# A change to a kernel

A Trainium2 kernel in raw Bass for eight cores. Each change is traced through the code before it is run; then its result is given, and at the end why.

## The inputs

From the reference program:

~~~python
D_MODEL = 1024
BATCH = 4
SEQ = 4096
DEPTH = 1
N_MEM = 256
CONV_WIDTH = D_MODEL
CONV_K = 3
POOL_WINDOWS = (2, 4, 8, 16)
POOL_GROUPS = len(POOL_WINDOWS)
POOL_WIDTH = D_MODEL
POOL_GROUP_DIM = POOL_WIDTH // POOL_GROUPS
X_HEADS = 4
X_HEAD_DIM = D_MODEL // X_HEADS
X_WIDTH = X_HEADS * X_HEAD_DIM
N_BRANCH = 3
D_FF = ((8 * D_MODEL // 3 + 255) // 256) * 256
EPS = 1e-6
IN_SPLITS = (CONV_WIDTH, CONV_WIDTH, CONV_WIDTH, POOL_WIDTH, X_WIDTH, D_MODEL, D_MODEL, D_MODEL)
D_IN = sum(IN_SPLITS)
kernel_name = "hybrid_gated_conv_pool_memxattn_block"
def setup_inputs(seed: int = 0) -> dict:
    key = jax.random.key(seed)
    ks = jax.random.split(key, 20)
    f32 = jnp.float32
    L = DEPTH
    def nrm(k, shape, fan_in):
        return jax.random.normal(k, shape, f32) * (fan_in ** -0.5)
    def gain(k, shape):
        return 1.0 + 0.05 * jax.random.normal(k, shape, f32)
    return {
        "x": jax.random.normal(ks[0], (BATCH, SEQ, D_MODEL), f32),
        "mem": jax.random.normal(ks[1], (BATCH, N_MEM, D_MODEL), f32),
        "norm_mix": gain(ks[2], (L, D_MODEL)),
        "w_in": nrm(ks[3], (L, D_MODEL, D_IN), D_MODEL),
        "conv_w": nrm(ks[4], (L, CONV_K, CONV_WIDTH), CONV_K),
        "w_conv_out": nrm(ks[5], (L, CONV_WIDTH, D_MODEL), CONV_WIDTH),
        "w_pool": nrm(ks[6], (L, POOL_GROUPS, POOL_GROUP_DIM, POOL_GROUP_DIM), POOL_GROUP_DIM),
        "pool_scale": gain(ks[7], (L, POOL_WIDTH)),
        "norm_mem": gain(ks[8], (L, D_MODEL)),
        "w_kv": nrm(ks[9], (L, D_MODEL, 2 * X_WIDTH), D_MODEL),
        "w_xattn_out": nrm(ks[10], (L, X_WIDTH, D_MODEL), X_WIDTH),
        "w_out": nrm(ks[11], (L, D_MODEL, D_MODEL), D_MODEL),
        "norm_ffn": gain(ks[12], (L, D_MODEL)),
        "w_gate": nrm(ks[13], (L, D_MODEL, D_FF), D_MODEL),
        "w_up": nrm(ks[14], (L, D_MODEL, D_FF), D_MODEL),
        "w_down": nrm(ks[15], (L, D_FF, D_MODEL), D_FF),
        "norm_final": gain(ks[16], (D_MODEL,)),
    }
~~~

## The kernel

This version passes the check below. Parts that the changes do not touch are left out, as marked.

~~~python
import numpy as np
import concourse.bass as bass
import concourse.mybir as mybir
from concourse.bass_utils import run_bass_kernel_spmd
F32 = mybir.dt.float32
BF16 = mybir.dt.bfloat16
AF = mybir.ActivationFunctionType
ALU = mybir.AluOpType
AX = mybir.AxisListType
P = 128
D = 1024
KC = 8
TM = 1024
HALO = 20
TH = TM + HALO
B3 = TH // 3
TOK0 = 32
HC = TOK0 + TM
NT = TM // P
DIN = 8192
DFF = 2816
NF = DFF // P
NMEM = 256
SW = 2048
RING = 12
EPS = 1e-6
N_CORES = 8
class Plan:
    ENG = ("pe", "act", "dve", "pool", "sp")
    NDS = {"sp": 16, "pool": 8, "act": 4}
    def __init__(self):
        self.ops = {e: [] for e in self.ENG}
        self.cnt = {e: 0 for e in self.ENG}
        self.seen = {e: {} for e in self.ENG}
        self.last_w = {}
        self.readers = {}
        self.dma_n = {"sp": 0, "pool": 0, "act": 0}
        self.dma_uses = {}
    def op(self, eng, fn, reads=(), writes=(), dma=False):
        deps = set()
        for k in reads:
            if k in self.last_w:
                deps.add(self.last_w[k])
        for k in writes:
            if k in self.last_w:
                deps.add(self.last_w[k])
            deps.update(self.readers.get(k, ()))
        if dma:
            i = self.dma_n[eng] % self.NDS[eng]
            self.dma_n[eng] += 1
            semkey = ("dma", eng, i)
            uses = self.dma_uses.get(semkey, 0)
            if uses > 0:
                deps.add((semkey, 16 * uses))
            self.dma_uses[semkey] = uses + 1
            token = (semkey, 16 * (uses + 1))
        else:
            semkey = eng
            self.cnt[eng] += 1
            token = (eng, self.cnt[eng])
        best = {}
        for sk, v in deps:
            if v > best.get(sk, 0):
                best[sk] = v
        waits = []
        for sk, v in best.items():
            if sk == "pe" and eng == "pe":
                continue
            if self.seen[eng].get(sk, 0) >= v:
                continue
            self.seen[eng][sk] = v
            waits.append((sk, v))
        self.ops[eng].append((waits, fn, semkey, 16 if dma else 1))
        for k in reads:
            self.readers.setdefault(k, []).append(token)
        for k in writes:
            self.last_w[k] = token
            self.readers[k] = []
        return token
def build_program():
    nc = bass.Bass("TRN2", target_bir_lowering=False)
    def din(name, shape):
        return nc.dram_tensor(name, list(shape), F32, kind="ExternalInput")
# ... lines 84 to 88 left out
    w_in_d = din("w_in", (DIN // 256, P, SW))
    w_qt_d = din("w_q_t", (4, P, SW))
    w_pt_d = din("w_p_t", (4, P, SW))
    w_co_d = din("w_conv_out", (4, P, SW))
    w_pool_d = din("w_pool", (P, SW))
    w_kv_d = din("w_kv", (8, P, SW))
    w_xo_d = din("w_xattn_out", (4, P, SW))
# ... lines 96 to 98 left out
    out_d = nc.dram_tensor("out", [2 * TM, D], F32, kind="ExternalOutput")
    a_scr = nc.dram_tensor("a_scr", [P, 8 * D], BF16, kind="Internal")
    pc_scr = nc.dram_tensor("pc_scr", [4, P, SW], BF16, kind="Internal")
    vo_scr = nc.dram_tensor("vo_scr", [4, P, SW], BF16, kind="Internal")
    x1_scr = nc.dram_tensor("x1_scr", [2, NT, P, D], F32, kind="Internal")
    def sb(name, shape, dt):
        return nc.alloc_sbuf_tensor(name, list(shape), dt)
    ring = sb("ring", (P, RING, SW), BF16)
    HA = sb("hA", (P, KC, HC), BF16)
    AR = sb("arena", (P, 44 * 1024), BF16)
    def atoms(a0, n):
        return AR[:, a0 * 1024:(a0 + n) * 1024]
    def kA(a0, n=1):
        return [("A", a) for a in range(a0, a0 + n)]
    A_Z, A_P, A_M, A_H, A_X = 0, 8, 16, 24, 32
    zT = atoms(A_Z, 8).rearrange("p (k t) -> p k t", k=8)
    PT = atoms(A_P, 8).rearrange("p (k t) -> p k t", k=8)
    mT = atoms(A_M, 8).rearrange("p (k t) -> p k t", k=8)
    HB = atoms(A_H, 8).rearrange("p (k t) -> p k t", k=8)
    actT = atoms(0, NF).rearrange("p (k t) -> p k t", k=NF)
    wdT = atoms(NF, NF).rearrange("p (k t) -> p k t", k=NF)
    def xb(i):
        return atoms(A_X + 2 * i, 2).bitcast(F32)
    def kX(i):
        return kA(A_X + 2 * i, 2)
    def xs(i):
        return atoms(A_P + 2 * i, 2).bitcast(F32)
    def kXs(i):
        return kA(A_P + 2 * i, 2)
    wpool = atoms(42, 2).rearrange("p (g k n) -> p g k n", g=4, k=2)
    memT = atoms(40, 2).rearrange("p (k t) -> p k t", k=KC)
    VP, VM = (PT, kA(A_P, 8)), (mT, kA(A_M, 8))
    V_A, V_PT, V_M = (VM, VP), (VP, VM), (VM, VP)
    T = [sb("tmp%d" % i, (P, TH), F32) for i in range(7)]
# ... lines 133 to 136 left out
    vT = sb("vT", (P, KC, NMEM), BF16)
    ident = sb("identb", (P, P), BF16)
    small = sb("smallc", (P, 96), F32)
    stat = sb("stat", (P, 96), F32)
# ... lines 141 to 144 left out
    PS = nc.alloc_psum_tensor("ps", [P, 4096], F32)
    plan = Plan()
    st = {"slot": 0, "pb": 0, "stat": 0, "hb": 0, "sm": 0}
    held, slots_held = set(), set()
    def act(fn, reads, writes):
        plan.op("act", fn, reads=reads, writes=writes)
    def dve(fn, reads, writes):
        plan.op("dve", fn, reads=reads, writes=writes)
    def spd(out, in_, reads, writes):
        plan.op("sp", lambda e: e.dma_start(out=out, in_=in_), reads=reads, writes=writes, dma=True)
    def banks(n):
        p = st["pb"]
        while True:
            if p + n > 8:
                p = 0
            if any((p + i) in held for i in range(n)):
                p += 1
                continue
            st["pb"] = (p + n) % 8
            return p
    def kB(b, n):
        return [("B", i) for i in range(b, b + n)]
    def bank(b, n=1):
        return PS[:, b * 512:(b + n) * 512]
    gen = {}
    class Ref:
        def __init__(self, kind, i):
            self.kind, self.i = kind, i
            self.g = gen[(kind, i)] = gen.get((kind, i), 0) + 1
        def key(self):
            assert gen[(self.kind, self.i)] == self.g, (self.kind, self.i)
            return (self.kind, self.i)
    def slot_new():
        while st["slot"] % RING in slots_held:
            st["slot"] += 1
        s = Ref("S", st["slot"] % RING)
        st["slot"] += 1
        return s
    def rg(s, a, b):
        return ring[:, s.key()[1], a:b]
    def slot_load(src, reads=()):
        s = slot_new()
        dst = rg(s, 0, SW)
        plan.op("pool", lambda e: e.dma_start(out=dst, in_=src), reads=list(reads), writes=[s.key()], dma=True)
        return s
    def lw(s, kc, c0):
        return rg(s, kc * 256 + c0, kc * 256 + c0 + P)
    def pe(mms, reads, writes):
        def fn(e):
            ins = None
            for (o, l, r, s0, s1) in mms:
                ins = e.matmul(o, l, r, start=s0, stop=s1)
            return ins
        plan.op("pe", fn, reads=reads, writes=writes)
    class Half:
        def __init__(self, hf):
            self.hf = hf
        def rhs(self, kc, a, n):
            if self.hf == 0:
                return HA[:, kc, TOK0 + a:TOK0 + a + n]
            return HB[:, kc, a:a + n]
        def keys(self, a, n):
            t0, t1 = a // P, (a + n - 1) // P
            if self.hf == 0:
                return [("HA", t + 1) for t in range(max(t0, 0), t1 + 1)] + ([("HA", 0)] if a < 0 else [])
            return kA(A_H, 8)
    H0, H1 = Half(0), Half(1)
    FIRST = ((0, HALO + 3 * P), (HALO + 3 * P, 3 * P), (HALO + 6 * P, 2 * P))
    kHA = [("HA", t) for t in range(NT + 1)]
    class Unit:
        def __init__(self, w, slot, src, halo=False):
            self.w, self.slot = w, slot
            self.src = src
            self.halo = halo
            self.n = 3 if halo else 2
            self.early = False
            self.b = banks(self.n)
        def block(self, i):
            off, step = FIRST[i]
            a = off - HALO
            rhs, keys = self.src
            o = PS[:, (self.b + i) * 512:(self.b + i) * 512 + step]
            pe([(o, self.w(kc), rhs(kc, a, step), kc == 0, kc == KC - 1) for kc in range(KC)],
               [self.slot.key()] + keys(a, step), kB(self.b + i, 1))
# ... lines 229 to 239 left out
        def ps(self):
            if self.halo:
                return bank(self.b, 3).rearrange("p (n c) -> p n c", n=3)[:, :, 0:B3]
            return bank(self.b, 2)
        def keys(self):
            return kB(self.b, self.n)
    def like(ap, unit):
        if unit.halo:
            return ap.rearrange("p (n c) -> p n c", n=3)
        return ap
    def proj(slot, jj, H, halo=False):
        return Unit(lambda kc: lw(slot, kc, jj * P), slot, (H.rhs, H.keys), halo)
    def fixed(slot, jj, view, keylist):
        return Unit(lambda kc: lw(slot, kc, jj * P), slot,
                    ((lambda kc, a, n: view[:, kc, a:a + n]), (lambda a, n: keylist)))
    def next_hb():
        b = Ref("hb", st["hb"] % 4)
        st["hb"] += 1
        return b
    def hbt(b):
        return hb[b.key()[1]]
    def cols(n):
        c = st["stat"] % 32
        if c + n > 32:
            st["stat"] += 32 - c
            c = 0
        st["stat"] += n
        return c
    def sq(src, keys, c, rows=P):
        b = next_hb()
        junk = hbt(b)[:rows, :]
        act(lambda e: e.activation(out=junk, in_=src, func=AF.Square, accum_out=stat[:rows, c:c + 1]),
            keys, [b.key(), ("st", c)])
        return b
    def rstd(c, n, rows=P):
        sd, rs = stat[:rows, 32 + c:32 + c + n], stat[:rows, 64 + c:64 + c + n]
        act(lambda e: e.activation(out=sd, in_=stat[:rows, c:c + n], func=AF.Sqrt, bias=EPS, scale=1.0 / D),
            [("st", c + i) for i in range(n)], [("st", 32 + c + i) for i in range(n)])
        dve(lambda e: e.reciprocal(out=rs, in_=sd), [("st", 32 + c + i) for i in range(n)],
            [("st", 64 + c + i) for i in range(n)])
    def scale(dst, dkeys, src, skeys, c, gi, rows=P):
        dve(lambda e: e.scalar_tensor_tensor(out=dst, in0=src, scalar=stat[:rows, 64 + c:65 + c], in1=gBs[gi][:rows, :],
                                             op0=ALU.mult, op1=ALU.mult),
            skeys + [("st", 64 + c), ("gB", gi)], dkeys)
    def trans_pe(b, rows=P, bk=None):
        bk = banks(1) if bk is None else bk
        pt = bank(bk).bitcast(BF16).rearrange("p (k t) -> p k t", k=8)
        src = hbt(b)
        def fn(e):
            ins = None
            for kc in range(KC):
                ins = e.transpose(pt[:, kc, 0:rows], src[:rows, kc * P:(kc + 1) * P], ident[:rows, :rows])
            return ins
        plan.op("pe", fn, reads=[b.key(), ("ident",)], writes=kB(bk, 1))
        return pt[:, :, 0:rows], kB(bk, 1)
    def evac(pt, dst, dkeys, on_dve):
        if on_dve:
            dve(lambda e: e.tensor_copy(out=dst, in_=pt[0]), pt[1], dkeys)
        else:
            act(lambda e: e.activation(out=dst, in_=pt[0], func=AF.Copy), pt[1], dkeys)
    def transpose(b, dst, dkeys, rows=P, on_dve=False):
        evac(trans_pe(b, rows), dst, dkeys, on_dve)
    def dma_transpose(b, dst, dkeys):
        src = hbt(b)
        plan.op("sp", lambda e: e.dma_start_transpose(out=dst, in_=src[:, :]), reads=[b.key()], writes=dkeys, dma=True)
    def load_gain(gi, which):
        spd(gBs[gi][:, :], gains_d[which], [], [("gB", gi)])
    def cw(j, k):
        return small[:, j * 3 + k: j * 3 + k + 1]
    def pscale(j):
        return small[:, 24 + j: 25 + j]
    def invc(g):
        return small[:, 32 + g * 16: 32 + (g + 1) * 16]
    def conv_a(j, u, tb):
        act(lambda e: e.activation(out=like(T[tb][:, (0 if u.halo else HALO):TH], u), in_=u.ps(), func=AF.Copy),
            u.keys(), [("T", tb)])
# ... lines 316 to 323 left out
            dve(lambda e: e.tensor_copy(out=pst[:, j, :], in_=pp[:, TH - 2:TH]), [("T", 1)], [("pst", j)])
# ... lines 325 to 330 left out
    def conv_c(j, u):
        if u.early:
            act(lambda e: e.activation(out=T[4][:, 0:TM], in_=u.ps(), func=AF.Copy), u.keys(), [("T", 4)])
            dve(lambda e: e.tensor_tensor(out=zT[:, j, :], in0=T[4][:, 0:TM], in1=T[2][:, 0:TM], op=ALU.mult),
                [("T", 4), ("T", 2)], kA(A_Z + j))
            return
        dve(lambda e: e.tensor_tensor(out=zT[:, j, :], in0=u.ps(), in1=T[2][:, 0:TM], op=ALU.mult),
            u.keys() + [("T", 2)], kA(A_Z + j))
# ... lines 339 to 350 left out
        ek = [("T", 5 + q % 2)]
# ... lines 352 to 359 left out
    class Soft:
        def __init__(self, c, ex, ek):
            self.c, self.ex, self.ek = c, ex, ek
        def finish(self):
# ... lines 364 to 373 left out
    def score_t(hf, hbi, i):
        dma_transpose(hbi, V_PT[hf][0][:, :, i * P:(i + 1) * P], V_PT[hf][1])
    def merge_chunk(hf, H, j, S, hook):
# ... lines 377 to 382 left out
        act(lambda e, u=u: e.activation(out=sa[:, 0:TM], in_=u.ps(), func=AF.Sigmoid), u.keys(), [("T", 0)])
# ... lines 384 to 396 left out
        act(lambda e, u=u: e.activation(out=sp_[:, 0:TM], in_=u.ps(), func=AF.Sigmoid), u.keys(), [("T", 1)])
        src, sk, k = up, 4, 1
# ... lines 399 to 420 left out
        act(lambda e, u=u: e.activation(out=sx[:, 0:TM], in_=u.ps(), func=AF.Sigmoid), u.keys(), [("T", 2)])
# ... lines 422 to 425 left out
        dve(lambda e: e.tensor_tensor(out=V_M[hf][0][:, j, :], in0=mm_[:, 0:TM], in1=sx[:, 0:TM], op=ALU.add),
            [("T", 3), ("T", 2)], V_M[hf][1][j:j + 1])
    def kv_proj(slots, dst, key, mid=None):
        for hlf in range(2):
            b = banks(2)
            mms = []
            for q in range(4):
                s, jj = slots[(hlf * 4 + q) // 2], q % 2
                for kc in range(KC):
                    mms.append((PS[:, b * 512 + q * 256:b * 512 + (q + 1) * 256], lw(s, kc, jj * P), memT[:, kc, :],
                                kc == 0, kc == KC - 1))
            pe(mms, [s.key() for s in slots[2 * hlf:2 * hlf + 2]] + kA(40, 2), kB(b, 2))
            act(lambda e, b=b, hlf=hlf: e.activation(
                out=dst[:, hlf * 4:(hlf + 1) * 4, :].rearrange("p k t -> p (k t)"), in_=bank(b, 2), func=AF.Copy),
                kB(b, 2), [(key,)])
            if hlf == 0 and mid:
                mid()
    def a_fold(slots, between):
        n = 0
        for h in range(4):
            s = slots[h]
            for hlf in range(2):
                b = banks(2)
                mms = []
                for q in range(4):
                    kc = hlf * 4 + q
                    for dc in range(2):
                        mms.append((PS[:, b * 512 + q * 256:b * 512 + (q + 1) * 256],
                                    rg(s, dc * D + kc * P, dc * D + (kc + 1) * P), kT[:, 2 * h + dc, :],
                                    dc == 0, dc == 1))
                pe(mms, [s.key(), ("kT",)], kB(b, 2))
                o = mT[:, hlf * 4:(hlf + 1) * 4, h * 256:(h + 1) * 256]
                i = bank(b, 2).rearrange("p (k m) -> p k m", k=4)
                wr = kA(A_M + hlf * 4, 4)
                if n % 2 == 0:
                    act(lambda e, o=o, i=i: e.activation(out=o, in_=i, func=AF.Copy, scale=1.0 / 16.0), kB(b, 2), wr)
                else:
                    dve(lambda e, o=o, i=i: e.tensor_scalar(out=o, in0=i, scalar1=1.0 / 16.0, scalar2=None, op0=ALU.mult),
                        kB(b, 2), wr)
                if n in between:
                    between[n]()
                n += 1
        spd(a_scr.ap(), atoms(A_M, 8), kA(A_M, 8), [("a_scr",)])
    def fold_piece(g, sPT, sXO, dst, which, hlf):
        b = banks(2)
        mms = []
        for q in range(4):
            kc = hlf * 4 + q
            o = PS[:, b * 512 + q * 256:b * 512 + (q + 1) * 256]
            for c2 in range(2):
                if which == 0:
                    l, r = rg(sPT, c2 * D + kc * P, c2 * D + (kc + 1) * P), wpool[:, g, c2, :]
                else:
                    h, mc = kc // 2, kc % 2
                    l = vT[:, 2 * h + c2, mc * P:(mc + 1) * P]
                    r = rg(sXO, (2 * h + c2) * 256, (2 * h + c2 + 1) * 256)
                mms.append((o, l, r, c2 == 0, c2 == 1))
        pe(mms, ([sPT.key()] + kA(42, 2)) if which == 0 else [sXO.key(), ("vT",)], kB(b, 2))
        o = rg(dst, hlf * 1024, (hlf + 1) * 1024)
        if hlf == 0:
            act(lambda e: e.activation(out=o, in_=bank(b, 2), func=AF.Copy), kB(b, 2), [dst.key()])
        else:
            dve(lambda e: e.tensor_copy(out=o, in_=bank(b, 2)), kB(b, 2), [dst.key()])
            scr, key = (pc_scr, "pc_scr") if which == 0 else (vo_scr, "vo_scr")
            spd(scr[g], rg(dst, 0, SW), [dst.key()], [(key, g)])
    def fold_g(g, sPT, sXO):
        out = (slot_new(), slot_new())
        for which in range(2):
            for hlf in range(2):
                fold_piece(g, sPT, sXO, out[which], which, hlf)
        return out
    def o_load(hf, i):
        q = i % 4
        r0 = HALO + hf * TM + i * P
        spd(xb(q), x_d[r0:r0 + P, :], [], kX(q))
    def o_tile(hf, i, sO):
        q = i % 4
        b = banks(2)
        mms = []
        for nb in range(2):
            for kc in range(KC):
                s = sO[nb * 2 + kc // 4]
                mms.append((bank(b + nb), V_M[hf][0][:, kc, i * P:(i + 1) * P], rg(s, (kc % 4) * 512, (kc % 4 + 1) * 512),
                            kc == 0, kc == KC - 1))
        pe(mms, [s.key() for s in sO] + V_M[hf][1], kB(b, 2))
        dve(lambda e: e.tensor_tensor(out=xb(q), in0=bank(b, 2), in1=xb(q), op=ALU.add), kB(b, 2) + kX(q), kX(q))
        spd(x1_scr[hf, i], xb(q), kX(q), [("x1s", hf, i)])
    class Norm:
        def __init__(self, src, skeys, then=None):
            self.c = cols(1)
            self.src, self.skeys, self.then = src, skeys, then
            self.b = sq(src, skeys, self.c)
            c = self.c
            act(lambda e: e.activation(out=stat[:, 32 + c:33 + c], in_=stat[:, c:c + 1], func=AF.Sqrt, bias=EPS,
                                       scale=1.0 / D), [("st", c)], [("st", 32 + c)])
        def finish(self):
            c = self.c
            dve(lambda e: e.reciprocal(out=stat[:, 64 + c:65 + c], in_=stat[:, 32 + c:33 + c]), [("st", 32 + c)],
                [("st", 64 + c)])
            scale(hbt(self.b)[:, :], [self.b.key()], self.src, self.skeys, c, 0)
            if self.then:
                self.then()
            return self.b
    class Pipe:
        def __init__(self, begin, end):
            self.begin, self.end = begin, end
            self.a, self.b = [], []
        def step(self, i=None):
            if self.b:
                self.end(*self.b.pop(0))
            if self.a:
                o, k = self.a.pop(0)
                self.b.append((o.finish(), k))
            if i is not None:
                self.a.append((self.begin(i), i))
    def c_trans(b, i, on_dve=False):
        dma_transpose(b, HA[:, :, TOK0 + i * P:TOK0 + (i + 1) * P], [("HA", i + 1)])
    xq = {}
    def x_view(tk, kh, p):
        t0 = TOK0 + tk * 512 + p * P
        return HA[:, kh * 4:(kh + 1) * 4, t0:t0 + P]
    def x_slots():
        for n in ("11+22", "21+22", "11+12"):
            xq[n] = slot_new()
            slots_held.add(xq[n].key()[1])
    def x_sums(p):
        x11, x12, x21, x22 = x_view(0, 0, p), x_view(0, 1, p), x_view(1, 0, p), x_view(1, 1, p)
        lo, hi = [("HA", p + 1)], [("HA", p + 5)]
        def dst(n):
            return ring[:, xq[n].key()[1], :].rearrange("p (k t) -> p k t", k=4)[:, :, p * P:(p + 1) * P]
        def tt(o, i0, i1, op, rd, wr):
            dve(lambda e: e.tensor_tensor(out=o, in0=i0, in1=i1, op=op), rd, wr)
        tt(dst("11+22"), x11, x22, ALU.add, lo + hi, [xq["11+22"].key()])
        tt(dst("11+12"), x11, x12, ALU.add, lo, [xq["11+12"].key()])
        n2 = dst("21+22")
        dve(lambda e: e.scalar_tensor_tensor(out=n2, in0=x21, scalar=-1.0, in1=x22, op0=ALU.mult, op1=ALU.subtract),
            hi, [xq["21+22"].key()])
        tt(x12, x12, x22, ALU.subtract, lo + hi, lo)
        tt(x21, x21, x11, ALU.subtract, lo + hi, hi)
    wx = [kT[:, :, :].rearrange("p k t -> p (k t)"), vT[:, :, :].rearrange("p k t -> p (k t)")]
    wxk = [[("kT",)], [("vT",)]]
    def w_sums(c, s):
        e_, ek = wx[c % 2], wxk[c % 2]
        sk = [s.key()]
        w = rg(s, 0, SW)
        pairs = w.rearrange("p (a b) -> p a b", a=2)
        w11, w22 = rg(s, 0, 512), rg(s, 1536, 2048)
        quads = w.rearrange("p (a b) -> p a b", a=4)
        mid = rg(s, 512, 1536).rearrange("p (a b) -> p a b", a=2)
        dve(lambda e: e.tensor_tensor(out=e_[:, 0:1024], in0=pairs[:, 0, :], in1=pairs[:, 1, :], op=ALU.add), sk, ek)
        dve(lambda e: e.tensor_tensor(out=e_[:, 1024:1536], in0=w11, in1=w22, op=ALU.add), sk, [("wA", c % 2)])
        dve(lambda e: e.tensor_tensor(out=mid, in0=quads[:, 0:4:2, :], in1=quads[:, 1:4:2, :], op=ALU.subtract), sk, sk)
    late = []
    def gate_up(c, s, Q, between):
        e_, ek, wa = wx[c % 2], wxk[c % 2], [("wA", c % 2)]
        q4, q5, q3, q1, q2 = Q
        T4, T5, T3, T1, T2 = [T[q] for q in Q]
        k5, k3, k1 = [("T", q5)], [("T", q3)], [("T", q1)]
        ks, kt, k2l, k2r = [("T", q4)], [("q4r", q4)], [("T", q2)], [("q2r", q2)]
        lo, hi = [("HA", t) for t in range(1, 5)], [("HA", t) for t in range(5, 9)]
        bA = banks(3)
        bC, bD = bA + 1, bA + 2
        def xs_(n):
            return (lambda k: ring[:, xq[n].key()[1], k * 512:(k + 1) * 512]), [xq[n].key()]
        def xh(tk, kh):
            return (lambda k: HA[:, kh * 4 + k, TOK0 + tk * 512:TOK0 + (tk + 1) * 512]), (hi if tk else lo)
        def ws_(o):
            return (lambda k: rg(s, o + k * P, o + (k + 1) * P)), [s.key()]
        def we(o, keys):
            return (lambda k: e_[:, o + k * P:o + (k + 1) * P]), keys
        def prod(b, w, x, first):
            mms = [(bank(b), w[0](k), x[0](k), first and k == 0, k == 3) for k in range(4)]
            def fn(e):
                ins = None
                for (o, l, r, s0, s1) in mms:
                    ins = e.matmul(o, l, r, start=s0, stop=s1, skip_group_check=True)
                return ins
            plan.op("pe", fn, reads=w[1] + x[1], writes=kB(b, 1))
        def cp(o, b, wr, fn=AF.Copy, sc=1.0):
            act(lambda e: e.activation(out=o, in_=bank(b), func=fn, scale=sc), kB(b, 1), wr)
        def tt(o, i0, i1, op, rd, wr):
            dve(lambda e: e.tensor_tensor(out=o, in0=i0, in1=i1, op=op), rd, wr)
        L, R = slice(0, 512), slice(512, 1024)
        prod(bC, ws_(512), xh(1, 1), True)
        cp(T4[:, L], bC, ks)
        prod(bD, ws_(1536), xs_("11+12"), True)
        tt(T4[:, R], bank(bD), T4[:, L], ALU.add, kB(bD, 1) + ks, kt)
        prod(bA, we(1024, wa), xs_("11+22"), True)
        tt(T5[:, L], bank(bA), T4[:, R], ALU.subtract, kB(bA, 1) + kt, k5)
        prod(bD, ws_(1024), xh(0, 0), False)
        cp(T1[:, L], bD, k1)
        while late:
            late.pop(0)()
        between()
        prod(bA, we(512, ek), xh(0, 1), True)
        prod(bC, ws_(0), xs_("21+22"), False)
        cp(T2[:, R], bC, k2r, AF.Silu, -1.0)
        two = T5[:, L].unsqueeze(1).broadcast_to((P, 2, 512))
        o2 = T3[:, 0:1024].rearrange("p (a b) -> p a b", a=2)
        ac = bank(bA, 2).rearrange("p (a b) -> p a b", a=2)
        tt(o2, ac, two, ALU.add, kB(bA, 2) + k5 + k2r, k3)
        act(lambda e: e.activation(out=T2[:, L], in_=T3[:, L], func=AF.Silu), k3, k2l)
        prod(bD, we(0, ek), xh(1, 0), False)
        tt(T1[:, R], bank(bD), T3[:, R], ALU.add, k3 + kB(bD, 1), k1)
        late.append(lambda: tt(actT[:, c, :], T1[:, 0:TM], T2[:, 0:TM], ALU.mult, k1 + k2l + k2r, kA(c)))
    spd(grow, gains_d[0, 0:1, :], [], [("T", 0)])
    spd(T[6][0:HALO, 0:D], x_d[0:HALO, :], [], [("T", 6)])
    for i in range(NT):
        spd(xs(i), x_d[HALO + i * P:HALO + (i + 1) * P, :], [], kXs(i))
    spd(small[:, :], small_d.ap(), [], [("small",)])
    plan.op("pool", lambda e: e.dma_start(out=ident[:, :], in_=ident_d.ap()), writes=[("ident",)], dma=True)
    def conv_slots(g, after=((), (), ())):
        return [slot_load(w_in_d[4 * o + g], a) for o, a in zip((1, 2, 0), after)]
    cs = [None] * 4
    dve(lambda e: e.memset(tmp16[:, :], 1.0), [], [("tmp16",)])
    cs[0] = conv_slots(0, ((), kXs(5), kXs(7)))
    dve(lambda e: e.memset(ones, 1.0), [], [("T", 1)])
    for nb in range(2):
        b = banks(1)
        pe([(bank(b), ones, grow[:, nb * 512:(nb + 1) * 512], True, True)], [("T", 0), ("T", 1)], kB(b, 1))
        dve(lambda e, b=b, nb=nb: e.tensor_copy(out=gBs[0][:, nb * 512:(nb + 1) * 512], in_=bank(b)), kB(b, 1),
            [("gB", 0)])
    act(lambda e: e.activation(out=tmp16[:, 0:1], in_=tmp16[:, 1:2], func=AF.Sqrt), [("tmp16",)], [("tmp16",)])
    load_gain(1, 1)
    for mt in range(2):
        spd(xb(2 + mt), mem_d[mt * P:(mt + 1) * P, :], [], kX(2 + mt))
    an = {}
    def a_rows(i):
        return HALO if i == 0 else P
    def a_src(i):
        return (T[6][0:HALO, 0:D], [("T", 6)]) if i == 0 else (xs(i - 1), kXs(i - 1))
    def a1(i):
        rows = a_rows(i)
        src, keys = a_src(i)
        c = cols(1)
        jt = (2, 3, 5)[i % 3]
        act(lambda e: e.activation(out=T[jt][:rows, 0:D], in_=src, func=AF.Square, accum_out=stat[:rows, c:c + 1]),
            keys, [("T", jt), ("st", c)])
        an[i] = [None, c]
        act(lambda e: e.activation(out=stat[:rows, 32 + c:33 + c], in_=stat[:rows, c:c + 1], func=AF.Sqrt, bias=EPS,
                                   scale=1.0 / D), [("st", c)], [("st", 32 + c)])
    def a2(i):
        rows = a_rows(i)
        src, keys = a_src(i)
        c = an[i][1]
        b = an[i][0] = next_hb()
        dve(lambda e: e.reciprocal(out=stat[:rows, 64 + c:65 + c], in_=stat[:rows, 32 + c:33 + c]), [("st", 32 + c)],
            [("st", 64 + c)])
        scale(hbt(b)[:rows, :], [b.key()], src, keys, c, 0, rows)
    def ax(i, bk=None):
        an[i].append(trans_pe(an[i][0], a_rows(i), bk))
    def ae(i, on_dve):
        dst = HA[:, :, TOK0 - HALO:TOK0] if i == 0 else HA[:, :, TOK0 + (i - 1) * P:TOK0 + i * P]
        evac(an[i][2], dst, [("HA", i)], on_dve)
    wb = T[4][:, 0:512].bitcast(BF16)
    dve(lambda e: e.memset(T[4][:, 0:512], 0.5), [], [("T", 4)])
    def warm(n):
        pe([(bank(7), wb[:, 0:P], wb[:, 0:512], True, True) for _ in range(n)], [("T", 4)], kB(7, 1))
    held.add(7)
    warm(4)
    a1(0)
# ... lines 687 to 690 left out
    warm(1)
    ae(0, True)
    a1(2)
    a2(2)
    ax(1)
    warm(5)
    ae(1, True)
    a1(3)
    ax(2)
    warm(8)
    ae(2, False)
    a2(3)
    ax(3)
    warm(2)
    ae(3, True)
    held.clear()
    uc = [proj(cs[0][0], jj, H0, halo=True) for jj in range(2)]
    for u in uc:
        held.update(range(u.b, u.b + 3))
# ... lines 710 to 714 left out
    a2(5)
    a2(6)
    ax(4, uc[0].b + 2)
    ae(4, True)
    ax(5, uc[1].b + 2)
    ae(5, True)
    a2(7)
    ax(6)
    ae(6, False)
    uc[0].block(1)
    a2(8)
    ax(7)
    ae(7, False)
    uc[1].block(1)
    ax(8)
    ae(8, False)
    for u in uc:
        u.block(2)
    held.clear()
    ws = {}
    ws["k"] = [slot_load(w_kv_d[g]) for g in range(4)]
    plan.op("pool", lambda e: e.dma_start(out=atoms(42, 2), in_=w_pool_d.ap()), writes=kA(42, 2), dma=True)
    cs[1] = conv_slots(1)
    mem_b = []
    for u, tb in ((uc[0], 0), (uc[1], 3)):
        for i, (off, n) in enumerate(FIRST):
            act(lambda e, u=u, tb=tb, i=i, off=off, n=n: e.activation(
                out=T[tb][:, off:off + n], in_=PS[:, (u.b + i) * 512:(u.b + i) * 512 + n], func=AF.Copy),
                kB(u.b + i, 1), [("T", tb)])
    for mt in range(2):
        c = cols(1)
        b = sq(xb(2 + mt), kX(2 + mt), c)
        rstd(c, 1)
        scale(hbt(b)[:, :], [b.key()], xb(2 + mt), kX(2 + mt), c, 1)
        mem_b.append(b)
    for jj in range(2):
        u = proj(cs[0][1], jj, H0, halo=True).run()
        conv_b(0, jj, u, 0 if jj == 0 else 3)
        u = proj(cs[0][2], jj, H0).run()
        u.early = True
        conv_c(jj, u)
        if jj == 0:
            for mt in range(2):
                transpose(mem_b[mt], memT[:, :, mt * P:(mt + 1) * P], kA(40, 2), on_dve=(mt == 1))
    def conv_units(hf, H, j, slots, between=()):
        sC, sU, sB = slots
        jj = j % 2
        tb = 0 if jj == 0 else 3
        bt = list(between) + [None] * 3
        halo = hf == 0
        u = proj(sC, jj, H, halo=halo).run()
        conv_a(j, u, tb)
        if bt[0]:
            bt[0]()
        u = proj(sU, jj, H, halo=halo).run()
        conv_b(hf, j, u, tb)
        if bt[1]:
            bt[1]()
        u = proj(sB, jj, H).run()
        u.early = hf == 0
        conv_c(j, u)
        if bt[2]:
            bt[2]()
    def b_load(i):
        spd(xb(i % 4), x_d[HALO + TM + i * P:HALO + TM + (i + 1) * P, :], [], kX(i % 4))
    b_c = {}
    def b_sq(i):
        if i % 4 == 0:
            b_c["c"] = cols(4)
        b_c[i] = (sq(xb(i % 4), kX(i % 4), b_c["c"] + i % 4), b_c["c"] + i % 4)
        if i % 4 == 3:
            rstd(b_c["c"], 4)
    def b_fin(i):
        b, c = b_c[i]
        scale(hbt(b)[:, :], [b.key()], xb(i % 4), kX(i % 4), c, 0)
        if i + 4 < NT:
            b_load(i + 4)
    def b_trans(i):
        dma_transpose(b_c[i][0], HB[:, :, i * P:(i + 1) * P], kA(A_H, 8))
    def b_hook(j, pos):
        s_tail()
        if pos == 1:
            if j in (1, 4):
                for i in range(4):
                    b_sq((j - 1) // 3 * 4 + i)
            if j in (2, 3, 5, 6):
                i = {2: 0, 3: 2, 5: 4, 6: 6}[j]
                b_fin(i)
                b_trans(i)
                b_fin(i + 1)
                b_trans(i + 1)
        if pos == 2:
            if j == 6:
                load_gain(0, 2)
                for i in range(3):
                    o_load(0, i)
    kv_proj(ws["k"], kT, "kT")
    ws["q"] = [slot_load(w_qt_d[h]) for h in range(4)]
    ws["v"] = [slot_load(w_kv_d[4 + g]) for g in range(4)]
    conv_units(0, H0, 2, cs[1])
    a_fold(ws["q"], {})
    cs[2] = [slot_load(w_in_d[4 + 2])]
    conv_units(0, H0, 3, cs[1])
    cs[2] += [slot_load(w_in_d[8 + 2]), slot_load(w_in_d[2])]
    cs[3] = conv_slots(3)
    kv_proj(ws["v"], vT, "vT")
    sP0, sX0 = slot_load(w_pt_d[0]), slot_load(w_xo_d[0])
    for i in range(4):
        b_load(i)
    load_gain(1, 3)
    s_pend = []
    def s_tail():
        if s_pend:
            hf, o, i = s_pend.pop(0)
            score_t(hf, o.finish(), i)
    def s_step(H, i):
        s_tail()
        s_pend.append((H.hf, score(H, i), i))
    folded = None
    for j in range(4, 8):
        k = 2 * (j - 4)
        if j == 6:
            folded = (slot_new(), slot_new())
        def f0(j=j, k=k):
            if j >= 6:
                for hlf in range(2):
                    fold_piece(0, sP0, sX0, folded[j - 6], j - 6, hlf)
            s_step(H0, k)
        conv_units(0, H0, j, cs[j // 2], [f0, None, (lambda k=k: s_step(H0, k + 1))])
    gu0 = []
    def s_hook(j, pos):
        s_tail()
        if j in (4, 5) and pos == 2:
            if j == 4:
                x_slots()
            x_sums(2 * (j - 4))
            x_sums(2 * (j - 4) + 1)
        if j == 6 and pos == 0:
            gu0.extend(slot_load(w_gu_d[c]) for c in range(2))
        if j == 7 and pos == 2:
            w_sums(0, gu0[0])
    def merge(hf, H, first):
        folded = first
        for g in range(4):
            ld = lambda o: slot_load(w_in_d[4 * o + g])
            if hf == 0:
                sGa, sCo, sGp, sGx = ld(5), slot_load(w_co_d[g]), ld(6), ld(7)
                sPC, sVO = folded
                if g < 3:
                    sPn, sXn = slot_load(w_pt_d[g + 1]), slot_load(w_xo_d[g + 1])
            else:
                sGa, sCo = ld(5), slot_load(w_co_d[g])
                sPC = slot_load(pc_scr[g], [("pc_scr", g)])
                sGp, sGx = ld(6), ld(7)
                sVO = slot_load(vo_scr[g], [("vo_scr", g)])
            for jj in range(2):
                merge_chunk(hf, H, 2 * g + jj, (sGa, sCo, sGp, sPC, sGx, sVO), b_hook if hf == 0 else s_hook)
                if jj == 0 and hf == 0 and g < 3:
                    folded = fold_g(g + 1, sPn, sXn)
    merge(0, H0, folded)
    spd(atoms(A_P, 8), a_scr.ap(), [("a_scr",)], kA(A_P, 8))
    sO = [slot_load(w_out_d[q]) for q in range(4)]
    def o_begin(i):
        o_tile(0, i, sO)
        return Norm(xb(i % 4), kX(i % 4), (lambda: o_load(0, i + 3)) if i + 3 < NT else None)
    op = Pipe(o_begin, lambda b, i: c_trans(b, i))
    cs = [conv_slots(0), conv_slots(1), None, None]
    order = [[0, 1, 2], [3, 4, 5], [6, 7, None], [None]]
    for j in range(4):
        bt = [(lambda i=i: op.step(i)) for i in order[j]]
        conv_units(1, H1, j, cs[j // 2], bt)
        if j == 2:
            cs[2] = conv_slots(2)
            cs[3] = conv_slots(3)
    for j in range(4, 8):
        k = 2 * (j - 4)
        conv_units(1, H1, j, cs[j // 2], [(lambda k=k: s_step(H1, k)), None, (lambda k=k: s_step(H1, k + 1))])
    merge(1, H1, None)
    sO = []
    for i in range(3):
        o_load(1, i)
    TB = [2, 3, 4, 5, 6]
    roles = [[0, 1, 2, 3, 4, 5, 6], [0, 1, 2, 3, 4, 5, 6]]
    tn = {"n": 0}
    def t_new():
        q = TB[tn["n"] % 5]
        tn["n"] += 1
        return q
    def x1_load(hf, i):
        q = t_new()
        spd(T[q][:, 0:D], x1_scr[hf, i], [("x1s", hf, i)], [("T", q)])
        return q
    def o1(hf, i):
        if hf == 0 and i < NT:
            o_tile(1, i, sO)
            if i + 3 < NT:
                o_load(1, i + 3)
    WD = (4, 5, 6, 8, 9, 10, 12, 13, 14, 16, 17)
    LASTB = ((0, 512), (512, 256), (768, 256))
    CO = (0, 4, 1, 5, 2, 6, 3, 7)
    def ffn(hf):
        gu = list(gu0)
        while len(gu) < 4:
            gu.append(slot_load(w_gu_d[len(gu)]))
        gu0.clear()
        if hf == 0:
            sO.extend(slot_load(w_out_d[q]) for q in range(4))
        for c in range(NF):
            if hf == 0 and c in WD:
                q = 2 * WD.index(c)
                dst = atoms(NF + q, 2)
                plan.op("pool", lambda e, dst=dst, q=q: e.dma_start(out=dst, in_=w_down_d[:, q * D:(q + 2) * D]),
                        writes=kA(NF + q, 2), dma=True)
            r = roles[hf]
            gate_up(c, gu[c], r[:3] + r[3 + 2 * (c % 2):5 + 2 * (c % 2)],
                    lambda: c + 1 < NF and w_sums(c + 1, gu[c + 1]))
            if c >= 2:
                o1(hf, 2 * c - 4)
                o1(hf, 2 * c - 3)
            if c + 4 < NF:
                gu.append(slot_load(w_gu_d[c + 4]))
        while late:
            late.pop(0)()
        cq, cp, cx = [], [], []
        ydq = [x1_load(hf, 0)]
        if hf == 0:
            cq = [(x1_load(1, t), t) for t in CO[0:2]]
        for i in range(NT):
            b = banks(2)
            if hf == 0:
                for p in cx:
                    x_sums(p)
                cx = []
                for b_, t in cp:
                    c_trans(b_, t)
                    if t >= 4:
                        cx.append(t - 4)
                cp = []
                if 1 <= i <= 4:
                    for q2, t in cq:
                        cp.append((Norm(T[q2][:, 0:D], [("T", q2)]).finish(), t))
                    cq = [(x1_load(1, t), t) for t in CO[2 * i:2 * i + 2]]
                if i == 1:
                    gu0.extend(slot_load(w_gu_d[c]) for c in range(4))
                if i == NT - 1:
                    w_sums(0, gu0[0])
            def grp(kcs, nbs=(0, 1)):
                return [(bank(b + nb), actT[:, kc, i * P:(i + 1) * P], wdT[:, kc, nb * 512:(nb + 1) * 512],
                         kc == 0, kc == NF - 1) for nb in nbs for kc in kcs]
            last = hf == 1 and i == NT - 1
            if i == 0:
                pe(grp(range(NF - 2)), kA(0, NF - 2) + kA(NF, NF), kB(b, 2))
                pe(grp([NF - 2, NF - 1]), kA(NF - 2, 2) + kA(NF, NF), kB(b, 2))
            elif last:
                b = banks(3)
                for k, (c0, n) in enumerate(LASTB):
                    pe([(PS[:, (b + k) * 512:(b + k) * 512 + n], actT[:, kc, i * P:(i + 1) * P], wdT[:, kc, c0:c0 + n],
                         kc == 0, kc == NF - 1) for kc in range(NF)], kA(0, 2 * NF), kB(b + k, 1))
            else:
                pe(grp(range(NF)), kA(0, 2 * NF), kB(b, 2))
            q = ydq.pop(0)
            y = T[q][:, 0:D]
            r0 = hf * TM + i * P
            if last:
                final_tile(b, q, r0, i)
                continue
            dve(lambda e, b=b, y=y: e.tensor_tensor(out=y, in0=bank(b, 2), in1=y, op=ALU.add),
                kB(b, 2) + [("T", q)], [("T", q)])
            if i + 1 < NT:
                ydq.append(x1_load(hf, i + 1))
            c = cols(1)
            junk = T[i % 2][:, 0:D]
            act(lambda e, c=c, y=y, junk=junk: e.activation(out=junk, in_=y, func=AF.Square, accum_out=stat[:, c:c + 1]),
                [("T", q)], [("T", i % 2), ("st", c)])
            rstd(c, 1)
            scale(y, [("T", q)], y, [("T", q)], c, 1)
            spd(out_d[r0:r0 + P, :], y, [("T", q)], [("out", hf, i)])
    def final_tile(b, q, r0, i):
        c = cols(3)
        yk = [("y7", k) for k in range(3)]
        for k, (c0, n) in enumerate(LASTB):
            y = T[q][:, c0:c0 + n]
            dve(lambda e, y=y, k=k, n=n: e.tensor_tensor(out=y, in0=PS[:, (b + k) * 512:(b + k) * 512 + n], in1=y, op=ALU.add),
                kB(b + k, 1) + [("T", q)], [yk[k]])
            junk = T[1][:, c0:c0 + n]
            act(lambda e, c=c, y=y, junk=junk, k=k: e.activation(out=junk, in_=y, func=AF.Square,
                                                                 accum_out=stat[:, c + k:c + k + 1]),
                [yk[k]], [("T", 1), ("st", c + k)])
            yg = T[0][:, c0:c0 + n]
            dve(lambda e, y=y, yg=yg, c0=c0, n=n: e.tensor_tensor(out=yg, in0=y, in1=gBs[1][:, c0:c0 + n], op=ALU.mult),
                [yk[k], ("gB", 1)], [("yg", k), ("T", 0)])
            if k == 1:
                dve(lambda e: e.tensor_tensor(out=stat[:, c:c + 1], in0=stat[:, c:c + 1], in1=stat[:, c + 1:c + 2],
                                              op=ALU.add), [("st", c), ("st", c + 1)], [("st", c)])
                dve(lambda e: e.tensor_scalar(out=stat[:, c:c + 1], in0=stat[:, c:c + 1], scalar1=1.0 / D, scalar2=EPS,
                                              op0=ALU.mult, op1=ALU.add), [("st", c)], [("st", c)])
        act(lambda e: e.activation(out=stat[:, 32 + c:33 + c], in_=stat[:, c + 2:c + 3], func=AF.Sqrt,
                                   bias=stat[:, c:c + 1], scale=1.0 / D), [("st", c), ("st", c + 2)], [("st", 32 + c)])
        dve(lambda e: e.reciprocal(out=stat[:, 64 + c:65 + c], in_=stat[:, 32 + c:33 + c]), [("st", 32 + c)],
            [("st", 64 + c)])
        rs = stat[:, 64 + c:65 + c]
        a0, a1 = T[0][:, 0:512], T[0][:, 512:1024]
        o0, o1_ = T[q][:, 0:512], T[q][:, 512:1024]
        dve(lambda e: e.tensor_scalar(out=o0, in0=a0, scalar1=rs, scalar2=None, op0=ALU.mult),
            [("yg", 0), ("st", 64 + c)], [yk[0]])
        act(lambda e: e.mul(out=o1_, in_=a1, mul=rs), [("yg", 1), ("yg", 2), ("st", 64 + c)], [yk[1], yk[2]])
        plan.op("sp", lambda e: e.dma_start(out=out_d[r0:r0 + P, 0:512], in_=o0), reads=[yk[0]],
                writes=[("out", 1, i, 0)], dma=True)
        plan.op("sp", lambda e: e.dma_start(out=out_d[r0:r0 + P, 512:1024], in_=o1_), reads=[yk[1], yk[2]],
                writes=[("out", 1, i, 1)], dma=True)
    ffn(0)
    ffn(1)
    plan.op("sp", lambda e: e.nop(), reads=[("out", hf, i) for hf in range(2) for i in range(NT)]
            + [("out", 1, NT - 1, nb) for nb in range(2)])
    sems = {}
    for e in Plan.ENG:
        sems[e] = nc.alloc_semaphore("c_" + e)
    for q in Plan.NDS:
        for i in range(Plan.NDS[q]):
            sems[("dma", q, i)] = nc.alloc_semaphore("d_%s%d" % (q, i))
    def runner(ename):
        def f(eng):
            for waits, fn, semkey, inc in plan.ops[ename]:
                for sk, v in waits:
                    eng.wait_ge(sems[sk], v)
                ins = fn(eng)
                ins.then_inc(sems[semkey], inc)
        return f
    with nc.Block() as block:
        block.tensor(runner("pe"))
        block.scalar(runner("act"))
        block.vector(runner("dve"))
        block.gpsimd(runner("pool"))
        block.sync(runner("sp"))
    return nc
def _host_inputs(inputs):
# ... lines 1051 to 1053 left out
    B, S, _ = x.shape
# ... lines 1055 to 1059 left out
    def pack(w):
        n = w.shape[1] // 256
        return np.ascontiguousarray(w.reshape(KC, P, n, 256).transpose(2, 1, 0, 3)).reshape(n, P, SW)
    def pack_t(w):
        return np.ascontiguousarray(w.T.reshape(4, 2, P, D).transpose(0, 2, 1, 3)).reshape(4, P, SW)
    w_in = f(inputs["w_in"])[0]
    wg = f(inputs["w_gate"])[0].reshape(KC, P, NF, P)
    wu = f(inputs["w_up"])[0].reshape(KC, P, NF, P)
    wgu = np.stack([wg, wu], axis=0).transpose(3, 2, 0, 1, 4)
    wo = f(inputs["w_out"])[0].reshape(2, 4, P, 2, 512).transpose(3, 0, 2, 1, 4)
    shared = {
# ... lines 1071 to 1075 left out
        "w_out": np.ascontiguousarray(wo).reshape(4, P, SW),
        "w_gate_up": np.ascontiguousarray(wgu).reshape(NF, P, SW),
        "w_down": np.ascontiguousarray(f(inputs["w_down"])[0].reshape(NF, P, D).transpose(1, 0, 2)).reshape(P, NF * D),
    }
    in_maps = []
# ... lines 1081 to 1101 left out
_CACHE = {}
def kernel(**inputs):
    in_maps, (B, S) = _host_inputs(inputs)
    if "nc" not in _CACHE:
        _CACHE["nc"] = build_program()
    nc = _CACHE["nc"]
    res = run_bass_kernel_spmd(nc, in_maps, core_ids=list(range(N_CORES)))
    out = np.empty((B, S, D), np.float32)
    for c in range(N_CORES):
        b, half = c // 2, c % 2
        out[b, half * 2 * TM:(half + 1) * 2 * TM] = np.asarray(res.results[c]["out"], dtype=np.float32)
    return out
~~~

## The check

Each version is built for the chip and then run in the instruction-level simulator with its race detector on. The run must end, and the outputs must be finite and agree with the reference within bounds. A version can fail by a data race, a semaphore race, a deadlock, NaN or inf, wrong values, a read of memory that it has not written, or a refusal by the build. The simulator fills memory that was never written with NaN and refuses most reads of bytes that still belong to an earlier tile.

## Change 1, to the kernel above

~~~diff
--- before.py
+++ after.py
@@ -572,11 +572,14 @@
         w11, w22 = rg(s, 0, 512), rg(s, 1536, 2048)
         quads = w.rearrange("p (a b) -> p a b", a=4)
         mid = rg(s, 512, 1536).rearrange("p (a b) -> p a b", a=2)
-        dve(lambda e: e.tensor_tensor(out=e_[:, 0:1024], in0=pairs[:, 0, :], in1=pairs[:, 1, :], op=ALU.add), sk, ek)
-        dve(lambda e: e.tensor_tensor(out=e_[:, 1024:1536], in0=w11, in1=w22, op=ALU.add), sk, [("wA", c % 2)])
-        dve(lambda e: e.tensor_tensor(out=mid, in0=quads[:, 0:4:2, :], in1=quads[:, 1:4:2, :], op=ALU.subtract), sk, sk)
-    late = []
-    def gate_up(c, s, Q, between):
+        def one():
+            dve(lambda e: e.tensor_tensor(out=e_[:, 0:1024], in0=pairs[:, 0, :], in1=pairs[:, 1, :], op=ALU.add), sk, ek)
+        def two():
+            dve(lambda e: e.tensor_tensor(out=e_[:, 1024:1536], in0=w11, in1=w22, op=ALU.add), sk, [("wA", c % 2)])
+            dve(lambda e: e.tensor_tensor(out=mid, in0=quads[:, 0:4:2, :], in1=quads[:, 1:4:2, :], op=ALU.subtract), sk, sk)
+        return one, two
+    late, late_act = [], []
+    def gate_up(c, s, Q, sums):
         e_, ek, wa = wx[c % 2], wxk[c % 2], [("wA", c % 2)]
         q4, q5, q3, q1, q2 = Q
         T4, T5, T3, T1, T2 = [T[q] for q in Q]
@@ -601,30 +604,37 @@
                     ins = e.matmul(o, l, r, start=s0, stop=s1, skip_group_check=True)
                 return ins
             plan.op("pe", fn, reads=w[1] + x[1], writes=kB(b, 1))
-        def cp(o, b, wr, fn=AF.Copy, sc=1.0):
-            act(lambda e: e.activation(out=o, in_=bank(b), func=fn, scale=sc), kB(b, 1), wr)
+        def cp(o, b, wr, fn=AF.Copy, sc=1.0, rd=()):
+            act(lambda e: e.activation(out=o, in_=bank(b), func=fn, scale=sc), kB(b, 1) + list(rd), wr)
         def tt(o, i0, i1, op, rd, wr):
             dve(lambda e: e.tensor_tensor(out=o, in0=i0, in1=i1, op=op), rd, wr)
         L, R = slice(0, 512), slice(512, 1024)
         prod(bC, ws_(512), xh(1, 1), True)
         cp(T4[:, L], bC, ks)
+        while late_act:
+            late_act.pop(0)()
         prod(bD, ws_(1536), xs_("11+12"), True)
         tt(T4[:, R], bank(bD), T4[:, L], ALU.add, kB(bD, 1) + ks, kt)
+        if sums:
+            sums[0]()
         prod(bA, we(1024, wa), xs_("11+22"), True)
         tt(T5[:, L], bank(bA), T4[:, R], ALU.subtract, kB(bA, 1) + kt, k5)
         prod(bD, ws_(1024), xh(0, 0), False)
         cp(T1[:, L], bD, k1)
         while late:
             late.pop(0)()
-        between()
+        if sums:
+            sums[1]()
+        prod(bC, ws_(0), xs_("21+22"), False)
         prod(bA, we(512, ek), xh(0, 1), True)
-        prod(bC, ws_(0), xs_("21+22"), False)
-        cp(T2[:, R], bC, k2r, AF.Silu, -1.0)
         two = T5[:, L].unsqueeze(1).broadcast_to((P, 2, 512))
         o2 = T3[:, 0:1024].rearrange("p (a b) -> p a b", a=2)
         ac = bank(bA, 2).rearrange("p (a b) -> p a b", a=2)
-        tt(o2, ac, two, ALU.add, kB(bA, 2) + k5 + k2r, k3)
-        act(lambda e: e.activation(out=T2[:, L], in_=T3[:, L], func=AF.Silu), k3, k2l)
+        tt(o2, ac, two, ALU.add, kB(bA, 2) + k5, k3)
+        def silu():
+            cp(T2[:, R], bC, k2r, AF.Silu, -1.0, k3)
+            act(lambda e: e.activation(out=T2[:, L], in_=T3[:, L], func=AF.Silu), k3, k2l)
+        late_act.append(silu)
         prod(bD, we(0, ek), xh(1, 0), False)
         tt(T1[:, R], bank(bD), T3[:, R], ALU.add, k3 + kB(bD, 1), k1)
         late.append(lambda: tt(actT[:, c, :], T1[:, 0:TM], T2[:, 0:TM], ALU.mult, k1 + k2l + k2r, kA(c)))
@@ -733,7 +743,6 @@
     held.clear()
     ws = {}
     ws["k"] = [slot_load(w_kv_d[g]) for g in range(4)]
-    plan.op("pool", lambda e: e.dma_start(out=atoms(42, 2), in_=w_pool_d.ap()), writes=kA(42, 2), dma=True)
     cs[1] = conv_slots(1)
     mem_b = []
     for u, tb in ((uc[0], 0), (uc[1], 3)):
@@ -810,18 +819,11 @@
                     o_load(0, i)
     kv_proj(ws["k"], kT, "kT")
     ws["q"] = [slot_load(w_qt_d[h]) for h in range(4)]
-    ws["v"] = [slot_load(w_kv_d[4 + g]) for g in range(4)]
+    cs[2] = conv_slots(2)
     conv_units(0, H0, 2, cs[1])
     a_fold(ws["q"], {})
-    cs[2] = [slot_load(w_in_d[4 + 2])]
     conv_units(0, H0, 3, cs[1])
-    cs[2] += [slot_load(w_in_d[8 + 2]), slot_load(w_in_d[2])]
-    cs[3] = conv_slots(3)
-    kv_proj(ws["v"], vT, "vT")
-    sP0, sX0 = slot_load(w_pt_d[0]), slot_load(w_xo_d[0])
-    for i in range(4):
-        b_load(i)
-    load_gain(1, 3)
+    ws["v"] = [slot_load(w_kv_d[4 + g]) for g in range(4)]
     s_pend = []
     def s_tail():
         if s_pend:
@@ -841,6 +843,15 @@
                     fold_piece(0, sP0, sX0, folded[j - 6], j - 6, hlf)
             s_step(H0, k)
         conv_units(0, H0, j, cs[j // 2], [f0, None, (lambda k=k: s_step(H0, k + 1))])
+        if j == 4:
+            kv_proj(ws["v"], vT, "vT")
+            plan.op("pool", lambda e: e.dma_start(out=atoms(42, 2), in_=w_pool_d.ap()), writes=kA(42, 2), dma=True)
+            sP0, sX0 = slot_load(w_pt_d[0]), slot_load(w_xo_d[0])
+            cs[3] = conv_slots(3)
+        if j == 5:
+            for i in range(4):
+                b_load(i)
+            load_gain(1, 3)
     gu0 = []
     def s_hook(j, pos):
         s_tail()
@@ -851,8 +862,9 @@
             x_sums(2 * (j - 4) + 1)
         if j == 6 and pos == 0:
             gu0.extend(slot_load(w_gu_d[c]) for c in range(2))
-        if j == 7 and pos == 2:
-            w_sums(0, gu0[0])
+        if j == 7 and pos == 1:
+            for w in w_sums(0, gu0[0]):
+                w()
     def merge(hf, H, first):
         folded = first
         for g in range(4):
@@ -927,14 +939,18 @@
                         writes=kA(NF + q, 2), dma=True)
             r = roles[hf]
             gate_up(c, gu[c], r[:3] + r[3 + 2 * (c % 2):5 + 2 * (c % 2)],
-                    lambda: c + 1 < NF and w_sums(c + 1, gu[c + 1]))
-            if c >= 2:
+                    w_sums(c + 1, gu[c + 1]) if c + 1 < NF else None)
+            if c >= 2 and hf == 0 and 2 * c - 4 < NT:
+                while late_act:
+                    late_act.pop(0)()
                 o1(hf, 2 * c - 4)
                 o1(hf, 2 * c - 3)
             if c + 4 < NF:
                 gu.append(slot_load(w_gu_d[c + 4]))
-        while late:
-            late.pop(0)()
+        for w in late_act + late:
+            w()
+        late.clear()
+        late_act.clear()
         cq, cp, cx = [], [], []
         ydq = [x1_load(hf, 0)]
         if hf == 0:
@@ -957,7 +973,8 @@
                 if i == 1:
                     gu0.extend(slot_load(w_gu_d[c]) for c in range(4))
                 if i == NT - 1:
-                    w_sums(0, gu0[0])
+                    for w in w_sums(0, gu0[0]):
+                        w()
             def grp(kcs, nbs=(0, 1)):
                 return [(bank(b + nb), actT[:, kc, i * P:(i + 1) * P], wdT[:, kc, nb * 512:(nb + 1) * 512],
                          kc == 0, kc == NF - 1) for nb in nbs for kc in kcs]
@@ -982,13 +999,18 @@
                 kB(b, 2) + [("T", q)], [("T", q)])
             if i + 1 < NT:
                 ydq.append(x1_load(hf, i + 1))
-            c = cols(1)
-            junk = T[i % 2][:, 0:D]
-            act(lambda e, c=c, y=y, junk=junk: e.activation(out=junk, in_=y, func=AF.Square, accum_out=stat[:, c:c + 1]),
-                [("T", q)], [("T", i % 2), ("st", c)])
-            rstd(c, 1)
-            scale(y, [("T", q)], y, [("T", q)], c, 1)
-            spd(out_d[r0:r0 + P, :], y, [("T", q)], [("out", hf, i)])
+            def norm(c=cols(1), y=y, q=q, i=i, r0=r0, junk=T[i % 2][:, 0:D], jk=("T", i % 2), hf=hf):
+                act(lambda e: e.activation(out=junk, in_=y, func=AF.Square, accum_out=stat[:, c:c + 1]),
+                    [("T", q)], [jk, ("st", c)])
+                rstd(c, 1)
+                scale(y, [("T", q)], y, [("T", q)], c, 1)
+                spd(out_d[r0:r0 + P, :], y, [("T", q)], [("out", hf, i)])
+            if hf == 0 and i == NT - 1:
+                rest = [t for t in range(7) if t not in (q, i % 2)]
+                roles[1] = rest + [i % 2, q]
+                late.append(norm)
+            else:
+                norm()
     def final_tile(b, q, r0, i):
         c = cols(3)
         yk = [("y7", k) for k in range(3)]
~~~

### Trace

1. The diff, in order.
   - `w_sums` returns `one` (writes `e_[:, 0:1024]`) and `two` (writes `e_[:, 1024:1536]` and `mid` in the slot).
   - `gate_up`: takes `sums`; flushes a new `late_act` list after the first copy; swaps the products on bC and bA; drops `k2r` from the reads of the `o2` add; defers both Silu ops (`T2[:, R]` from bC, `T2[:, L]` from T3).
   - The w_pool load (atoms 42, 43), the `cs[2]`, `ws["v"]`, `cs[3]`, `sP0`, `sX0` slots, `b_load` and gain 3 move.
   - `s_hook` runs `w_sums(0)` at pos 1.
   - `ffn`: flushes `late_act` before `o1` and at the end.
   - The norm and store of tile 7, half 0, are deferred into `late`, and `roles[1]` is rebuilt.

2. `one` and `two`. Does `two` overwrite `mid` before `one` reads the slot? Both are DVE operations; `two` writes `sk`, of which `one` is a reader, and `Plan.op` drops same-engine waits only for "pe". In gate c they write `wx[(c+1)%2]`, while gate c reads the other buffer; the readers from gate c-1 are already recorded. `gu[c+1]` exists, since four slots lead. Both are recorded before gate c+1 reads them. At c = 10 `sums` is None.

3. Deferred Silu and PSUM. Can bC be rewritten before its deferred read is recorded? `banks(3)` gives 0-2, then 3-5, then 0-2; from start 5 it gives 5-7, then 0-2; from start 2, 2-4 then 5-7. Neighbouring gates are always disjoint, and the flush comes in the next gate after one product on its own bC. `o_tile` takes two banks, but the flush precedes it. The final flush precedes `banks(2)` for tile 0. All reads of old bC are therefore recorded before a new write.

4. Bank conflict between DVE and ACT on bC. The add reads `bank(bA, 2)`, and the Silu carries `rd=k3`, which that add writes. The Trainium skill says two engines in one bank and quadrant collide even when both read; the wait on `k3` separates them. In bA the product restarts with `first` True after the T5 subtraction; in bC the product still continues the first one.

5. Temporaries in half 0: `roles[0]` is 0..6, so q3 = 2 always and (q1, q2) alternates (3,4), (5,6). T3 of gate c is rewritten by the add of gate c+1, recorded after the flush. The deferred multiply sits in `late`, popped after `late_act`. Order on ACT: the copy to T4 in gate c+1 waits only for PE, whose products do not need Silu c; no cycle.

6. Moved loads, slots of the 12-slot ring: cs0 0-2, k 3-6, cs1 7-9, q 10, 11, 0, 1, cs2 2-4, v 5-8 (recorded after the last use of cs1), sP0 9, sX0 10, cs3 11, 0, 1, folded 2, 3 at j = 6 (cs2 ended at j = 5). No `Ref` is used after its slot is reassigned, so `key()` does not assert. `vT` is written after j = 4 and first read by the fold at j = 7; wpool is loaded at j = 4 and read at j = 6; memT (atoms 40, 41) is untouched by `b_load` (32-39). `score`, `finish`, `merge_chunk`, `run` and `conv_b` are left out in part; nothing here depends on more than their printed lines.

7. Deferred norm. Which T is q for tile 7? `t_new` counts: n0 tile 0, n1-2 CO, n3 tile 1, n4-5, n6 tile 2, n7-8, n9 tile 3, n10-11, n12 tile 4, n13 tile 5, n14 tile 6, n15 tile 7. So tiles 4, 5, 6, 7 lie in T4, T5, T6, T2. With q = 2 and i % 2 = 1, rest = [0, 3, 4, 5, 6] and `roles[1]` = [0, 3, 4, 5, 6, 1, 2]. Gate 0 of half 1 uses q4=0, q5=3, q3=4, q1=5, q2=6; gate 1 uses q1=1, q2=2. The norm is popped in gate 0 before T1 or T2 is reused, so its recorded order is right.

8. Are the keys complete for T2 and T6? The store reads all 1024 columns under ("T", q): `spd(out_d[r0:r0 + P, :], y, [("T", q)], ...)`. Gate 1's first write of that tile is `cp(T2[:, R], bC, k2r, AF.Silu, -1.0, k3)`, whose write key is only ("q2r", 2). Its waits come from bank bC, `k3` (T4) and `q2r`. The write under ("T", 2), `T2[:, L]`, which would wait for the store, is the next ACT instruction. So columns 512-1023 of T[2] are written without a wait on the store.

9. Does something earlier carry that wait? Before it, ACT passes the copies to T4 (T0) and T1 ("T", 1), plus gate 0's Silu, whose `k2l` waits for tile 6's store. In gate 1 k5 is T3 and k3 is T4, whose earlier store is tile 4's. Half 1 makes no `o_load`, and the next SP transfer is `x1_load(1, 0)` after all gates. Nothing waits for tile 7's store, directly or through a later transfer.

10. The same question for gate 0: `T2[:, R]` is T6, read by tile 6's store. That store is issued after `x1_load(0, 7)`, so waiting for that load does not reach it, and tile 7's store is not waited for before either. It is unordered too.

11. How did the earlier code stand? There q2 was 4 and 6, q3 was 2. Tile 4's store came before `x1_load(0, 7)` on SP, and that load was waited for; tile 6's store came before tile 7's, which gate 0's `o2` write of T2 awaited. So a later transfer of the same queue had been waited for in both cases. The Trainium skill says completion is not FIFO per issuing engine, so this was thin ordering; a checker that counts queue order accepts it. In the new version even that is gone.

12. Weighing. Slots, banks, sums and the Silu deferral close. The riskiest access is the ACT write of `T[2][:, 512:1024]` in gate 1 against the DMA read of tile 7's normalised output: only key ("T", 2) protects those bytes and the write names ("q2r", 2). By time the store probably finishes about a gate earlier, so values would likely stay right; a detector of unordered accesses should report it, with T6 likewise in gate 0. The forecast is a data race, with a pass possible if the detector judges only by time.

Verdict before the run: it fails with a data race (chance of passing: 27 in 100).

### Result

The version failed with a data race.

~~~text
RaceCondition: Single-core race (core 0)
WRITE(tmp6) without proper synchronization with prior op READ(tmp6) that updates d_sp0 to 144, but this WRITE only waited on d_sp0 >= 128. The prior op is SDMA packets on HWDGE queue of SP (qSPDynamicHW) engines 0,1,2,3,4,5,6,7,8,9,10,11,12,13,14,15 (#128 on engine 0).
Prior Instruction I-9885 :  SP DMACopy out=[dt.float32@out_set+786432:[[1024, 128], [1, 1024]]] in=[dt.float32@tmp6_set:[[1044, 128], [1, 1024]]] queue=qSPDynamicHW mode=Copy oob_is_err=True cce_op=AluOpType.bypass single_packet=False ant_dge_precooked=True  update:S[d_sp0]+=16
Current Instruction I-6944 : ACT Activation out=[dt.float32@tmp6_set+512:[[1044, 128], [1, 512]]] in=[dt.float32@ps_set+512:[[4096, 128], [1, 512]], 0, -1, 0] func=ActivationFunctionType.Silu  update:S[c_act]++1
~~~

## Trying a fix

Step 10 found it: `tmp6` is gate 0's T2, and output offset 786432 is row 768, tile 6's store. `T2[:, R]` must wait for `d_sp0` 144, but names only `k2r`. Adding `k2l` to its writes supplies that, and covers step 8's tile 7 store too.

~~~diff
--- before.py
+++ after.py
@@ -633,5 +633,5 @@
         tt(o2, ac, two, ALU.add, kB(bA, 2) + k5, k3)
         def silu():
-            cp(T2[:, R], bC, k2r, AF.Silu, -1.0, k3)
+            cp(T2[:, R], bC, k2l + k2r, AF.Silu, -1.0, k3)
             act(lambda e: e.activation(out=T2[:, L], in_=T3[:, L], func=AF.Silu), k3, k2l)
         late_act.append(silu)
~~~

The right-half Silu now waits for every recorded reader of ("T", q2), so both stores are ordered before it. `T4[:, R]` has the same partial key but reads `ks`, whose copy already waited. The norm that stores tile 7 is recorded in gate 0, before gate 1's Silu, so no cycle appears. No space or semaphore is added. The remaining risk is an unordered access later in half 1 that this first report hid. Chance of passing: 88 in 100.

The patched version passed the check.

The pass confirms the cure: the right-half Silu now waits for the store that reads the same columns. The unsafe overlap of that Silu with the store is given up. `T2[:, L]` now also waits on `c_act` for the right-half Silu, which has become the last writer of `k2l`. `T4[:, R]` needs no such mend, because its add reads `ks` from a copy that has waited. The pass covers the tile 7 pair as well, though no run reported that pair, and the patched version was not run on a chip.

## Why change 1 failed

For a compute instruction `Plan.op` derives waits from keys only, so a write must name the key under which a pending DMA reads its bytes, unless another wait already orders it after that read.

In the passing kernel the same write named `k2r` alone too. Its gate 0 used T[4], and its gate 1 T[6]; in each case a later SP transfer had been awaited. Within one ring a later packet's write comes after an earlier packet's read. The store and the later transfer each cover 128 partitions and so all 16 engines, so the full count of the later one showed that the store's reads were done.

On a chip nothing orders that write after the DMA read, and the Trainium skill makes the completion semaphore the ordering, so harm is possible; its frequency is not run.

The trace in hindsight. Step 8 decided it by setting the write's key against the store's, and step 10 named the reported pair. Some details are false, though none bears on the fault. Step 2's "At c = 10 `sums` is None" is wrong: NF is 2816 / 128 = 22, so `sums` is None at c = 21. Step 3's "always disjoint" fails where two `o_tile` calls stand between gates (0-2, then 3-4 and 5-6, then 0-2 again); there the flush before `o1` protects the deferred read of bC. Step 5's copy to T4 does not wait only for PE: its write of `ks` also waits for gate c's DVE add that read `T4[:, L]`, but that add does not need Silu c. Where `o_tile` calls bring a bank of gate c back, a product of gate c+1 does wait for Silu c, but the flush has recorded that Silu earlier on ACT, so there is still no cycle.

The result settles step 12's doubt whether a detector judging only by time would pass: it objected to missing order. T[6] is met before the T[2] pair that step 12 put first. The T[2] pair was not reported; the patched version has neither, since `k2l` follows q2. Step 11 was wrong to call the earlier order thin: completion is not FIFO, but reads on a ring are done before a later packet's write there, and that was the order needed. Step 6's claim that no `Ref` is used after its slot is reassigned does reach into left-out lines, such as those of `run` and `merge_chunk`; the patched version, which built without an assertion, supports it.

To carry over. When buffer roles are permuted or a DMA's store is deferred in a key-tracked plan, check that each partial write under its own key also names the whole buffer's key that the pending DMA reads, or is ordered after an access that has waited for that DMA or for a later transfer of the same queue that covers all its engines, since an older role order may have supplied the wait by chance.
